# A change to a kernel

A Trainium2 kernel in raw Bass for eight cores. Each change is traced through the code before it is run; then its result is given, and at the end why.

## The inputs

From the reference program:

~~~python
D_MODEL = 1024
BATCH = 8
SEQ = 2048
DEPTH = 4
N_MIXERS = 2
N_A = (DEPTH + 1) // 2
N_B = DEPTH // 2
CONV_WIDTH = 31
POOL_WINDOWS = (2, 4, 8, 16)
N_POOL_GROUPS = len(POOL_WINDOWS)
POOL_GROUP = D_MODEL // N_POOL_GROUPS
D_FF = int(math.ceil(8 * D_MODEL / 3 / 256) * 256)
DN_ALPHA = float((2 * DEPTH) ** 0.25)
DN_BETA = float((8 * DEPTH) ** -0.25)
LN_EPS = 1e-5
kernel_name = "hybrid_conformer_conv_multiscale_pool_deepnorm"
def setup_inputs(seed: int = 0) -> dict:
    key = jax.random.key(seed)
    ks = jax.random.split(key, 24)
    f32 = jnp.float32
    D, C = D_MODEL, POOL_GROUP
    nrm = lambda k, shape, s: (jax.random.normal(k, shape, f32) * s).astype(f32)
    return {
        "x": nrm(ks[0], (BATCH, SEQ, D), 1.0),
        "a_w_in": nrm(ks[1], (N_A, D, 2 * D), D ** -0.5),
        "a_b_in": nrm(ks[2], (N_A, 2 * D), 0.01),
        "a_w_dw": nrm(ks[3], (N_A, CONV_WIDTH, 1, D), CONV_WIDTH ** -0.5),
        "a_b_dw": nrm(ks[4], (N_A, D), 0.01),
        "a_ln_g": 1.0 + nrm(ks[5], (N_A, D), 0.01),
        "a_ln_b": nrm(ks[6], (N_A, D), 0.01),
        "a_w_out": nrm(ks[7], (N_A, D, D), DN_BETA * D ** -0.5),
        "a_b_out": nrm(ks[8], (N_A, D), 0.01),
        "p_w": nrm(ks[9], (N_B, N_POOL_GROUPS, C, C), DN_BETA * C ** -0.5),
        "p_b": nrm(ks[10], (N_B, N_POOL_GROUPS, C), 0.01),
        "p_scale": 1.0 + nrm(ks[11], (N_B, D), 0.01),
        "ffn_w_gate": nrm(ks[12], (DEPTH, D, D_FF), D ** -0.5),
        "ffn_w_up": nrm(ks[13], (DEPTH, D, D_FF), D ** -0.5),
        "ffn_w_down": nrm(ks[14], (DEPTH, D_FF, D), DN_BETA * D_FF ** -0.5),
        "ln1_g": 1.0 + nrm(ks[15], (DEPTH, D), 0.01),
        "ln1_b": nrm(ks[16], (DEPTH, D), 0.01),
        "ln2_g": 1.0 + nrm(ks[17], (DEPTH, D), 0.01),
        "ln2_b": nrm(ks[18], (DEPTH, D), 0.01),
    }
~~~

## The kernel

This version passes the check below. Parts that the changes do not touch are left out, as marked.

~~~python
import contextlib
import numpy as np
import concourse.bass as bass
import concourse.mybir as mybir
from concourse.bass_utils import run_bass_kernel_spmd
F32 = mybir.dt.float32
BF16 = mybir.dt.bfloat16
AF = mybir.ActivationFunctionType
ALU = mybir.AluOpType
D = 1024
SEQ = 2048
NB = 8
DEPTH = 4
DFF = 2816
NJ = DFF // 128
HJ = NJ // 2
KW = 31
ALPHA = float((2 * DEPTH) ** 0.25)
EPS = 1e-5
NT = 512
NP = 2 * NT
# ... lines 22 to 28 stand in the diff
POOL_W = (2, 4, 8, 16)
SELF_WIN = 1000000000
class Sched:
    ENGS = ("pe", "act", "dve", "pool", "sp")
    DMA_LAT = 4.0
    DMA_RATE = 280.0e3
    SEM_LAT = 0.3
    TABLE = 1.28
    SLACK = {"pe": 0.25, "act": 0.1, "dve": 0.1, "pool": 0.0, "sp": 0.0}
    def __init__(self):
# ... lines 39 to 41 left out
        self.last_w = {}
        self.readers = {}
# ... lines 44 to 46 left out
        self.boost = 0.0
    def op(self, eng, fn, reads=(), writes=(), dma=None, dur=0.7, size=0, boost=0.0, table=None, lat=0.0):
        self.items.append((eng, fn, tuple(reads), tuple(writes), dma, dur, size, boost + self.boost, table, lat))
    def plan(self):
        n = len(self.items)
        preds = [set() for _ in range(n)]
        last_w, readers = {}, {}
        for i, it in enumerate(self.items):
# ... lines 55 to 74 left out
        for i in range(n - 1, -1, -1):
            it = self.items[i]
            tail = 0.0
            for s in succs[i]:
                same = self.items[s][0] == it[0] and it[4] is None
# ... lines 80 to 90 left out
        table = None
        order = []
        self.when = [0.0] * n
        while len(order) < n:
# ... lines 95 to 110 left out
            if it[8] is not None:
                if it[8] != table:
                    fin += self.TABLE
                table = it[8]
# ... lines 115 to 118 left out
            for s in succs[i]:
                same = self.items[s][0] == e and it[4] is None
                ready[s] = max(ready[s], fin + (0.0 if same else self.SEM_LAT))
# ... lines 122 to 124 left out
        self.order = order
        for i in order:
            self.commit(self.items[i])
    def commit(self, item):
        eng, fn, reads, writes, dma = item[:5]
        idx = len(self.ops[eng])
        deps = []
        for r in reads:
# ... lines 133 to 141 stand in the diff
                if pidx < idx - SELF_WIN or eng == "pe":
                    continue
            if self.seen[eng].get(sk, 0) >= val:
                continue
            if need.get(sk, 0) < val:
                need[sk] = val
        for sk, val in need.items():
            self.seen[eng][sk] = val
        if dma is None:
# ... lines 151 to 153 left out
        else:
            self.semkeys.add(dma)
            self.dcnt[dma] = self.dcnt.get(dma, 0) + 1
            tick = (dma, 16 * self.dcnt[dma], eng, idx, True)
            inc = (dma, 16)
# ... lines 159 to 165 left out
    def final_wait(self, eng, keys):
        need = {}
        for k in keys:
            t = self.last_w.get(k)
            cands = list(self.readers.get(k, ()))
            if t is not None:
                cands.append(t)
            for (sk, val, *_r) in cands:
                if need.get(sk, 0) < val:
                    need[sk] = val
        self.ops[eng].append((list(need.items()), None, None))
def _columns():
    at = {}
    n = 0
    def add(name, width):
        nonlocal n
        at[name] = n
        n += width
    add("g1", 8 * DEPTH)
# ... lines 185 to 199 stand in the diff
    at["raw"] = n
    for l in range(2):
        add(f"hb{l}", 16)
        add(f"sa{l}", 8)
    add("ag1", 8 * DEPTH)
    add("ab1", 8 * DEPTH)
    add("ag2", 8 * DEPTH)
    add("ab2", 8 * DEPTH)
    at["end"] = n
    return at
COL = _columns()
def build(layers):
    nc = bass.Bass("TRN2", target_bir_lowering=False)
    def dram(name, shape, kind="ExternalInput", dt=F32):
        return nc.dram_tensor(name, list(shape), dt, kind=kind).ap()
# ... lines 215 to 226 stand in the diff
        def sb(name, shape, dt=F32):
            return es.enter_context(nc.sbuf_tensor("sb_" + name, list(shape), dt))
        R = sb("R", [128, 8, SEQ])
        xT = sb("xT", [128, 2, 8, NP], BF16)
# ... lines 231 to 237 stand in the diff
        lnS = sb("lnS", [128, 2, NT])
        lnQ = sb("lnQ", [128, 2, NT])
        lnX = sb("lnX", [128, 2, NT])
        sgF = sb("sgF", [128, 2, NT])
# ... lines 242 to 247 stand in the diff
        Yb = Y[:].bitcast(BF16)
# ... lines 249 to 255 stand in the diff
            return cst[:, o:o + n]
        def RK(c, q, part=None):
            if q < 3:
                return [("R", c, q)]
            return [("R", c, q, p) for p in ((0, 1) if part is None else (part,))]
        def rq(c, q):
            return R[:, c, q * NT:(q + 1) * NT]
        PE_MM = 0.218
        DV = 0.72
        BOOST = 1000.0
        EVICT = 5000.0
# ... lines 267 to 274 stand in the diff
                                                  op0=ALU.mult),
                 reads=[("C0",)], writes=[("CD", name)], dur=0.2, boost=9 * BOOST)
        def consts():
            for l in range(2):
                derive(f"hb{l}", 16, f"bin{l}", 0.5)
                derive(f"sa{l}", 8, f"scale{l}", 1.0 / ALPHA)
            for k in ("1", "2"):
                derive("ag" + k, 8 * DEPTH, "g" + k, ALPHA)
                derive("ab" + k, 8 * DEPTH, "b" + k, ALPHA)
            S.op("dve", lambda e: e.tensor_tensor(out=col("ab2", 8, 8), in0=col("ab2", 8, 8),
                                                  in1=col("bout1", 0, 8), op=ALU.add),
                 reads=[("C0",), ("CD", "ab2")], writes=[("CD", "ab2")], dur=0.2, boost=8 * BOOST)
            for l in range(2):
                o = 16 * l
                S.op("dve", lambda e, l=l: e.tensor_tensor(out=fx[:, 0, 8 * l:8 * l + 8],
                                                           in0=col(f"scale{l}", 0, 8),
                                                           in1=col(f"pb{l}", 0, 8), op=ALU.mult),
                     reads=[("C0",)], writes=[("FX", 0)], dur=0.2, boost=8 * BOOST)
# ... lines 293 to 296 left out
        def flip(k, n=2):
            v = flips.get(k, 0)
            flips[k] = v + 1
            return v % n
        class Ring:
# ... lines 302 to 305 left out
            def load(self, after=()):
                if self.loaded >= len(self.seq):
                    return
                slot = self.loaded % self.depth
                ap, width = self.seq[self.loaded][1:]
                self.loaded += 1
                S.op("pool", lambda e: e.dma_start(out=self.buf[:, slot, 0:width], in_=ap), reads=after,
                     writes=[(self.name, slot)], dma=f"d_{self.name}{slot}", dur=0.6, size=128 * width * 4,
                     boost=EVICT if self.name == "WF" else 0.0)
            def get(self, tag):
                assert self.seq[self.asked][0] == tag, (self.seq[self.asked][0], tag)
                slot = self.asked % self.depth
                self.asked += 1
                return slot
        order = []
        for L in layers:
# ... lines 322 to 325 left out
        for pr, L in order:
# ... lines 327 to 335 left out
        for pr, L in order:
# ... lines 337 to 354 left out
        hT32 = hT[:].bitcast(F32)
        def sums(st):
            if st in (0, 1):
                return (lnS[:, st, :], lnQ[:, st, :], [("LS", st, 0), ("LS", st, 1)], [("LQ", st, 0), ("LQ", st, 1)])
            if st == 2:
                return (hT32[:, 8, :], hT32[:, 9, :], [("HT", 8, 0), ("HT", 8, 1)], [("HT", 9, 0), ("HT", 9, 1)])
            p = st[1]
            return (lnS[:, 1, p * NH:(p + 1) * NH], lnQ[:, 1, p * NH:(p + 1) * NH], [("LS", 1, p)], [("LQ", 1, p)])
        def width(st):
            return NH if isinstance(st, tuple) else NT
        def tt(n):
            return DV if n == NT else 0.42
        def ln_acc(st, c, z, zkeys, z_first=None):
            s_, q_, sk, qk = sums(st)
            n = width(st)
            if c == 0:
                S.op("act", lambda e: e.activation(out=q_, in_=z, func=AF.Square),
                     reads=zkeys, writes=qk, dur=0.65)
                return
            i = flip("lnX")
            S.op("act", lambda e: e.activation(out=lnX[:, i, 0:n], in_=z, func=AF.Square),
                 reads=zkeys, writes=[("LX", i)], dur=0.65)
            if c == 1:
                z0, k0 = z_first
                S.op("dve", lambda e: e.tensor_tensor(out=s_, in0=z0, in1=z, op=ALU.add),
                     reads=list(k0) + list(zkeys), writes=sk, dur=tt(n))
            else:
                S.op("dve", lambda e: e.tensor_tensor(out=s_, in0=s_, in1=z, op=ALU.add),
# ... lines 383 to 388 stand in the diff
            n = width(st)
            def mm(e):
                e.matmul(ps[:, bm, 0:n], onesm, s_, start=True, stop=True)
                return e.matmul(ps[:, bq, 0:n], onesm, q_, start=True, stop=True)
            S.op("pe", mm, reads=sk + qk + [("C0",)], writes=[("PS", bm), ("PS", bq)], dur=1.75 * n / NT)
            i = flip("lnX")
            S.op("act", lambda e: e.activation(out=lnX[:, i, 0:n], in_=ps[:, bm, 0:n], func=AF.Square),
                 reads=[("PS", bm)], writes=[("LX", i)], dur=0.65)
            S.op("act", lambda e: e.activation(out=s_, in_=ps[:, bm, 0:n], func=AF.Copy),
                 reads=[("PS", bm)], writes=sk, dur=0.65)
            S.op("dve", lambda e: e.tensor_tensor(out=q_, in0=ps[:, bq, 0:n], in1=lnX[:, i, 0:n], op=ALU.subtract),
                 reads=[("PS", bq), ("LX", i)], writes=qk, dur=tt(n))
            S.op("act", lambda e: e.activation(out=q_, in_=q_, func=AF.Ln, bias=EPS, scale=1.0),
                 reads=qk, writes=qk, dur=0.7, table="exp")
            S.op("act", lambda e: e.activation(out=q_, in_=q_, func=AF.Exp, scale=-0.5),
                 reads=qk, writes=qk, dur=0.7, table="exp", boost=2 * EVICT)
            for c in range(8):
                z, zk = tiles[c]
                S.op("dve", lambda e, z=z: e.tensor_tensor(out=z, in0=z, in1=s_, op=ALU.subtract),
                     reads=list(zk) + sk, writes=zk, dur=tt(n))
                S.op("dve", lambda e, z=z: e.tensor_tensor(out=z, in0=z, in1=q_, op=ALU.mult),
                     reads=list(zk) + qk, writes=zk, dur=tt(n))
                out(c)
# ... lines 412 to 421 left out
        def to_R(c, q, g, b, keys, part=None):
# ... lines 423 to 428 left out
            S.op("act", lambda e: e.activation(out=R[:, c, lo:hi], in_=R[:, c, lo:hi], func=AF.Identity, bias=b,
                                               scale=g),
                 reads=RK(c, q, part) + [("C0",)] + keys, writes=RK(c, q, part), dur=0.86 if part is None else 0.5)
        def ln1_out(q, L):
            def out(c):
                to_xT(c, q, col("g1", 8 * L + c), col("b1", 8 * L + c))
                to_R(c, q, col("ag1", 8 * L + c), col("ab1", 8 * L + c), [("CD", "ag1"), ("CD", "ab1")])
            return out
        def ln2_out(q, L, part=None):
            lo, hi = span(q, part)
            def out(c):
                if L == DEPTH - 1:
                    to_R(c, q, col("g2", 8 * L + c), col("b2", 8 * L + c), [], part)
                    if c % 2 == 1:
                        S.op("sp", lambda e: e.dma_start(
                            out=y_d[c - 1:c + 1, :, lo:hi].rearrange("c p t -> p c t"),
                            in_=R[:, c - 1:c + 1, lo:hi]),
                            reads=RK(c - 1, q, part) + RK(c, q, part), writes=[("Y_D", c, q, part)],
                            dma=f"d_y{q}_{part}_{c}", dur=0.7, size=(hi - lo) * 1024)
                    return
                if L % 2 == 1:
                    to_xT(c, q, col("g2", 8 * L + c), col("b2", 8 * L + c))
                to_R(c, q, col("ag2", 8 * L + c), col("ab2", 8 * L + c), [("CD", "ag2"), ("CD", "ab2")])
            return out
        def ln2(q, L, st, banks, part=None):
            tiles = r_tiles(q, part)
# ... lines 455 to 457 left out
        def ffn_stage(pr, L):
            def bank():
                return flip("fb", 4)
            def down(c, h, w, wk, part=None):
# ... lines 462 to 466 left out
                def mm(e):
                    ins = None
                    for jj in range(HJ):
                        ins = e.matmul(ps[:, b, 0:n], w[:, jj * 128:(jj + 1) * 128], hT[:, jj, at:at + n],
                                       start=(jj == 0), stop=(jj == HJ - 1))
                    return ins
# ... lines 473 to 477 left out
            def up(hf, jj, h, slot):
                bg, bu = bank(), bank()
                def mm(e, off, b):
                    ins = None
                    for k in range(8):
                        ins = e.matmul(ps[:, b, :], wF[:, slot, off + k * 128:off + (k + 1) * 128],
                                       xT[:, pr, k, h * NT:(h + 1) * NT], start=(k == 0), stop=(k == 7))
                    return ins
                xk = [("XT", pr, c, h) for c in range(8)]
                S.op("pe", lambda e: mm(e, 0, bg), reads=[("WF", slot)] + xk,
                     writes=[("PS", bg), ("FSEQ",)], dur=8 * PE_MM)
                S.op("pe", lambda e: mm(e, 1024, bu), reads=[("WF", slot)] + xk,
                     writes=[("PS", bu), ("FSEQ",)], dur=8 * PE_MM)
                i = flip("sgF")
                S.op("act", lambda e: e.activation(out=sgF[:, i, :], in_=ps[:, bg, :], func=AF.Silu),
                     reads=[("PS", bg)], writes=[("SG", i)], dur=0.65, table="silu", boost=EVICT)
                S.op("dve", lambda e: e.tensor_tensor(out=hT[:, jj, h * NT:(h + 1) * NT], in0=ps[:, bu, :],
                                                      in1=sgF[:, i, :], op=ALU.mult),
                     reads=[("PS", bu), ("SG", i)], writes=[("HT", jj, h)], dur=DV, boost=EVICT)
            for hf in range(2):
                if (pr, L) == LAST and hf == 1:
                    held = []
                    for c in range(8):
                        if c < 5:
                            lo = c * HJ * 128
                            w = xT[:, 0].rearrange("p k n -> p (k n)")[:, lo:lo + HJ * 128]
                            ks = [("XT", 0, k, h) for k in range(lo // NP, (lo + HJ * 128 - 1) // NP + 1)
                                  for h in range(2)]
# ... lines 506 to 512 stand in the diff
                    for h in range(2):
                        for jj in range(HJ):
                            up(hf, jj, h, ringF.get(("gu", pr, L, hf, jj)))
                            ringF.load()
                        for part in ((None,) if h == 0 else (0, 1)):
                            for c in range(8):
                                down(c, h, *held[c], part)
                    continue
                apart = (pr, L) == order[0] and hf == 0
                for hs in ((0,), (1,)) if apart else ((0, 1),):
                    for jj in range(HJ):
                        slot = ringF.get(("gu", pr, L, hf, jj))
                        for h in hs:
                            up(hf, jj, h, slot)
                        ringF.load()
                for c in range(8):
                    slot = ringF.get(("d", pr, L, hf, c))
                    for h in range(2):
                        down(c, h, wF[:, slot, 0:HJ * 128], [("WF", slot)])
# ... lines 532 to 540 stand in the diff
            bv, bg = bk["in"]
            def mm(e, off, b):
                ins = None
                for k in range(8):
                    ins = e.matmul(ps[:, b, :], wM[:, slot, off + k * 128:off + (k + 1) * 128],
                                   xT[:, pr, k, h * NT:(h + 1) * NT], start=(k == 0), stop=(k == 7))
                return ins
            xk = [("XT", pr, k, h) for k in range(8)]
            S.op("pe", lambda e: mm(e, 0, bv), reads=[("WM", slot)] + xk, writes=[("PS", bv)], dur=8 * PE_MM)
            S.op("pe", lambda e: mm(e, 1024, bg), reads=[("WM", slot)] + xk, writes=[("PS", bg)], dur=8 * PE_MM)
            S.op("act", lambda e: e.activation(out=vbt[:], in_=ps[:, bv, :], func=AF.Identity,
                                               bias=col(f"hb{l}", c), scale=0.5),
                 reads=[("PS", bv), ("CD", f"hb{l}")], writes=[("VB",)], dur=0.74)
            S.op("act", lambda e: e.activation(out=tgt[:], in_=ps[:, bg, :], func=AF.Tanh,
# ... lines 555 to 564 stand in the diff
            i = flip("x4", NX4)
            b = bk["cv"]
            y, yk = yt[0][c], yt[2][c]
            if L == 0 and q < 2:
                wt = wF[:, c // 2, (c % 2) * 1024:(c % 2 + 1) * 1024].rearrange("p (m k) -> p m k", k=32)
                wk = [("WF", c // 2)]
            else:
                iw = flip("w4")
                wt = w4[:, iw, :, :]
# ... lines 574 to 612 stand in the diff
                if c % 2 == 0:
                    slot = ringM.get(("out", q, L, c // 2))
                b = bk["o"][c % 2]
                def mm(e, b=b, slot=slot, c=c):
# ... lines 617 to 630 stand in the diff
        def pool_head(q, L):
            S.op("dve", lambda e: e.tensor_copy(out=xh[:, q % 2, :, :], in_=R[:, :, (q + 1) * NT - PP:(q + 1) * NT]),
                 reads=[k for c in range(8) for k in RK(c, q)], writes=[("XH", q % 2)], dur=0.25)
            W = NT + PP
            for g in range(4):
                w = POOL_W[g]
                i = g % 2
# ... lines 638 to 644 stand in the diff
                    S.op("dve", lambda e, t=t, cs=cs: e.tensor_copy(out=t[:, :, 0:PP], in_=xh[:, (q - 1) % 2, cs, :]),
                         reads=[("XH", (q - 1) % 2)], writes=pk, dur=0.2)
                S.op("act", lambda e, t=t, cs=cs: e.activation(
                    out=t[:, :, PP:W], in_=R[:, cs, q * NT:(q + 1) * NT], func=AF.Copy),
                    reads=rk + pk, writes=pk, dur=1.1)
                n = W
                sh = 1
                for _ in range(g + 1):
                    n -= sh
                    S.op("dve", lambda e, t=t, n=n, sh=sh: e.tensor_tensor(
                        out=t[:, :, 0:n], in0=t[:, :, 0:n], in1=t[:, :, sh:sh + n], op=ALU.add),
                        reads=pk, writes=pk, dur=1.28)
                    sh *= 2
                o = PP - (w - 1)
                yk = [("Y", 2 * g), ("Y", 2 * g + 1)]
                S.op("dve", lambda e, t=t, cs=cs, o=o, w=w: e.scalar_tensor_tensor(
                    out=Yb[:, cs, 0:NT], in0=t[:, :, o:o + NT], scalar=1.0 / w,
                    in1=R[:, cs, q * NT:(q + 1) * NT], op0=ALU.mult, op1=ALU.subtract),
# ... lines 663 to 671 left out
        def pool_out(q, L, st, banks):
            l = L // 2
            tiles = r_tiles(q)
            slot = ringM.get(("p", q, L))
            for c in range(8):
                b = 6 + c % 2
                g, m = divmod(c, 2)
                def mm(e, b=b, g=g, m=m):
                    ins = None
                    for kk in range(2):
                        o = ((g * 2 + m) * 2 + kk) * 128
                        ins = e.matmul(ps[:, b, :], wM[:, slot, o:o + 128], Yb[:, 2 * g + kk, 0:NT],
                                       start=(kk == 0), stop=(kk == 1))
                    return ins
# ... lines 686 to 695 left out
        def first_load(q, eng="sp", after=()):
            for cp in range(4):
                S.op(eng, lambda e, cp=cp: e.dma_start(
# ... lines 699 to 701 left out
                    boost=BOOST * (4 - q))
        def first_cast(q):
            pr, h = divmod(q, 2)
            for c in range(8):
# ... lines 706 to 708 left out
                S.op("dve", lambda e, c=c: e.tensor_scalar(out=rq(c, q), in0=rq(c, q), scalar1=ALPHA,
                                                           scalar2=col("bout0", c), op0=ALU.mult, op1=ALU.add),
                     reads=[*RK(c, q), ("C0",)], writes=[*RK(c, q)], dur=0.5)
        def mixer_stage(pr, L):
            q0, q1 = 2 * pr, 2 * pr + 1
            def ins(c, qs, first):
                slot = ringM.get(("in", L, c))
                for q in qs:
                    conv_in(q, L, c, slot, first if q == 0 else USUAL)
                ringM.load()
            if L == 0 and pr == 0:
                first_cast(q0)
                first_cast(q1)
                for c in range(8):
                    ins(c, (q0, q1), FREE)
                    if c in (3, 5):
                        q = 2 if c == 3 else 3
                        first_load(q, "pool", [("UD", L, c, q0)])
                        first_cast(q)
                    if c >= 2:
# ... lines 729 to 734 stand in the diff
                        ins(c, (2, 3), USUAL)
                    conv_taps(q1, L, c, USUAL, Y_OWN)
                for _ in range(NWF):
                    ringF.load()
                conv_out(q0, L, FREE, Y_HT)
                for c in range(EARLY_IN, NEXT_IN):
                    ins(c, (2, 3), USUAL)
                conv_mid(q1, L, USUAL, Y_OWN)
                conv_out(q1, L, USUAL, Y_OWN)
                for c in range(NEXT_IN, 8):
                    ins(c, (2, 3), USUAL)
            elif L % 2 == 0:
                if L:
                    ln2(q0, L - 1, 0, (6, 7))
                    ln2(q1, L - 1, 1, (6, 7))
                    for c in range(8):
                        ins(c, (q0, q1), USUAL)
                for q in (q0, q1):
                    for c in range(8):
                        conv_taps(q, L, c, USUAL, Y_OWN)
                    conv_mid(q, L, USUAL, Y_OWN)
                    conv_out(q, L, USUAL, Y_OWN)
            else:
                ln2(q0, L - 1, 0, (4, 5))
                ln2(q1, L - 1, 1, (4, 5))
                pool_head(q0, L)
                pool_out(q0, L, 0, (4, 5))
                pool_head(q1, L)
                pool_out(q1, L, 1, (4, 5))
        for q in range(2):
            first_load(q)
        consts()
# ... lines 767 to 772 stand in the diff
            S.boost = 0.0
            ffn_stage(pr, L)
        S.boost = MIX
        ln2(0, DEPTH - 1, 0, (4, 5))
        ln2(1, DEPTH - 1, 1, (4, 5))
        ln2(2, DEPTH - 1, 0, (6, 7))
        ln2(3, DEPTH - 1, (1, 0), (4, 5), 0)
        ln2(3, DEPTH - 1, (1, 1), (6, 7), 1)
        S.plan()
        S.final_wait("sp", [("Y_D", c, q, p) for q in range(4) for c in (1, 3, 5, 7)
                            for p in ((None,) if q < 3 else (0, 1))])
        sems = {k: es.enter_context(nc.semaphore(f"s_{k}")) for k in sorted(S.semkeys)}
# ... lines 785 to 789 left out
            def matmul(self, *a, **k):
                r = self.e.matmul(*a, **k)
                if self.first is None:
                    self.first = r
                return r
        def run(name, e):
            for waits, fn, inc in S.ops[name]:
                waits = list(waits)
# ... lines 798 to 800 left out
                for sk, val in waits:
                    e.wait_ge(sems[sk], val)
                if fn is not None:
                    if name == "pe":
                        px = FirstIns(e)
                        ins = fn(px)
                        first = px.first
                    else:
                        ins = fn(e)
# ... lines 810 to 812 left out
                    ins.then_inc(sems[inc[0]], inc[1])
        @block.tensor
        def _(e):
            run("pe", e)
        @block.scalar
        def _(e):
            run("act", e)
        @block.vector
        def _(e):
            run("dve", e)
        @block.gpsimd
        def _(e):
            run("pool", e)
        @block.sync
        def _(e):
            run("sp", e)
    return nc
def _cols8(v):
    return np.asarray(v, np.float32).reshape(-1, 128).T
def _prep(inputs, layers):
# ... lines 833 to 859 stand in the diff
        wu = f(inputs["ffn_w_up"][L]).reshape(8, 128, NJ, 128).transpose(2, 1, 0, 3).reshape(NJ, 128, 1024)
        m[f"wgu{L}"] = np.ascontiguousarray(np.concatenate([wg, wu], axis=2))
        wd = f(inputs["ffn_w_down"][L]).reshape(2, HJ, 128, 8, 128).transpose(0, 3, 2, 1, 4)
        m[f"wd{L}"] = np.ascontiguousarray(wd).reshape(16, 128, HJ * 128)
# ... lines 864 to 870 stand in the diff
            m[f"wp{L}"] = np.ascontiguousarray(wp).reshape(128, 2048)
    return m
_CACHE = {}
def _get_nc(layers):
    key = tuple(layers)
    if key not in _CACHE:
        _CACHE[key] = build(list(layers))
    return _CACHE[key]
def _run(inputs, x, layers):
    common = _prep(inputs, layers)
    nc = _get_nc(layers)
    in_maps = []
    for b in range(NB):
        mm = dict(common)
        mm["x"] = np.ascontiguousarray(x[b].T).reshape(8, 128, SEQ)
        in_maps.append(mm)
    res = run_bass_kernel_spmd(nc, in_maps, core_ids=list(range(NB)))
    ys = [np.asarray(r["y"], dtype=np.float32).reshape(D, SEQ).T for r in res.results]
    return np.ascontiguousarray(np.stack(ys, axis=0))
# ... lines 890 to 892 left out
~~~

## The check

Each version is built for the chip and then run in the instruction-level simulator with its race detector on. The run must end, and the outputs must be finite and agree with the reference within bounds. A version can fail by a data race, a semaphore race, a deadlock, NaN or inf, wrong values, a read of memory that it has not written, or a refusal by the build. The simulator fills memory that was never written with NaN and refuses most reads of bytes that still belong to an earlier tile.

## Change 1, to the kernel above

~~~diff
--- before.py
+++ after.py
@@ -22,7 +22,7 @@
 NH = NT // 2
 UP = 32
 PP = 16
-XW = NT + 28
+XW = NH + 12
 NWF = 4
 NWM = 3
 NX4 = 3
@@ -133,9 +133,10 @@
             if r in self.last_w:
                 deps.append(self.last_w[r])
         for w in writes:
-            if w in self.last_w:
+            if self.readers.get(w):
+                deps.extend(self.readers[w])
+            elif w in self.last_w:
                 deps.append(self.last_w[w])
-            deps.extend(self.readers.get(w, ()))
         need = {}
         for (sk, val, peng, pidx, pdma) in deps:
             if (not pdma) and peng == eng and dma is None:
@@ -185,15 +186,15 @@
     add("b1", 8 * DEPTH)
     add("g2", 8 * DEPTH)
     add("b2", 8 * DEPTH)
-    add("sel", 32)
+    add("sel", 16)
     add("ones", 128)
+    add("same", 128)
     add("invc", 16)
     for l in range(2):
         add(f"bin{l}", 16)
-        add(f"lag{l}", 256)
-        add(f"bdw{l}", 8)
-        add(f"lng{l}", 8)
-        add(f"lnb{l}", 8)
+        add(f"bdw{l}", 16)
+        add(f"lng{l}", 16)
+        add(f"lnb{l}", 16)
         add(f"bout{l}", 8)
         add(f"scale{l}", 8)
         add(f"pb{l}", 8)
@@ -215,12 +216,13 @@
     x_d = dram("x", [8, 128, SEQ])
     y_d = dram("y", [8, 128, SEQ], kind="ExternalOutput")
     cst_d = dram("cst", [128, COL["raw"]])
+    lag_d = dram("lag", [2, 128, 512])
     wgu_d = {L: dram(f"wgu{L}", [NJ, 128, 2048]) for L in layers}
     wd_d = {L: dram(f"wd{L}", [16, 128, HJ * 128]) for L in layers}
     win_d = {L: dram(f"win{L}", [8, 128, 2048]) for L in (0, 2)}
     wout_d = {L: dram(f"wout{L}", [4, 128, 2048]) for L in (0, 2)}
     wp_d = {L: dram(f"wp{L}", [128, 2048]) for L in (1, 3)}
-    ud = {L: dram(f"ud{L}", [8, 128, SEQ], kind="Internal", dt=BF16) for L in (0, 2)}
+    ud = {L: dram(f"ud{L}", [2, 8, 128, SEQ // 2], kind="Internal", dt=BF16) for L in (0, 2)}
     S = Sched()
     es = contextlib.ExitStack()
     with es:
@@ -231,7 +233,7 @@
         hT = sb("hT", [128, HJ, NP], BF16)
         wF = sb("wF", [128, NWF, 2048], BF16)
         wM = sb("wM", [128, NWM, 2048], BF16)
-        x4 = sb("x4", [128, NX4, 4, XW], BF16)
+        x4 = sb("x4", [128, NX4, 8, XW], BF16)
         w4 = sb("w4", [128, 2, 32, 32], BF16)
         ust = sb("ust", [128, 3, NT], BF16)
         Y = sb("Y", [128, 8, NT])
@@ -242,6 +244,7 @@
         vbt = sb("vbt", [128, NT])
         tgt = sb("tgt", [128, NT])
         cst = sb("cst", [128, COL["end"]])
+        lag = sb("lag", [128, 2, 512], BF16)
         xh = sb("xh", [128, 2, 8, PP])
         fx = sb("fx", [128, 2, 16])
         ps = es.enter_context(nc.psum_tensor("ps", [128, 8, NT], F32))
@@ -249,7 +252,8 @@
         pw = x4[:, 0:2].rearrange("p i g w -> p (i g w)").bitcast(F32).rearrange(
             "p (i c w) -> p i c w", i=2, c=2)
         onesm = cst[:, COL["ones"]:COL["ones"] + 128]
-        sel32 = cst[:, COL["sel"]:COL["sel"] + 32]
+        samem = cst[:, COL["same"]:COL["same"] + 128]
+        sel16 = cst[:, COL["sel"]:COL["sel"] + 16]
         invc = cst[:, COL["invc"]:COL["invc"] + 16]
         def col(name, i=0, n=1):
             o = COL[name] + i
@@ -267,8 +271,11 @@
         MIX = 200.0
         EARLY_IN = 5
         NEXT_IN = 7
+        def load_lags(l, after):
+            S.op("pool", lambda e: e.dma_start(out=lag[:, l, :], in_=lag_d[l]), reads=after, writes=[("LAG", l)],
+                 dma=f"d_lag{l}", dur=0.6, size=262144)
         S.op("sp", lambda e: e.dma_start(out=cst[:, 0:COL["raw"]], in_=cst_d), writes=[("C0",)],
-             dma="d_cst", size=480000, dur=0.6, boost=3.5 * BOOST)
+             dma="d_cst", size=128 * 4 * COL["raw"], dur=0.6, boost=3.5 * BOOST)
         def derive(name, n, src, mul, plus=None):
             dst = col(name, 0, n)
             S.op("dve", lambda e: e.tensor_scalar(out=dst, in0=col(src, 0, n), scalar1=mul, scalar2=None,
@@ -383,6 +390,39 @@
                      reads=sk + list(zkeys), writes=sk, dur=tt(n))
             S.op("dve", lambda e: e.tensor_tensor(out=q_, in0=q_, in1=lnX[:, i, 0:n], op=ALU.add),
                  reads=qk + [("LX", i)], writes=qk, dur=tt(n))
+        def phase_finish(st, tiles, banks, out):
+            bm, bq = banks
+            s_, q_, sk, qk = sums(st)
+            for t, k in ((s_, sk), (q_, qk)):
+                S.op("dve", lambda e, t=t: e.tensor_tensor(out=t[:, 0:NH], in0=t[:, 0:NH], in1=t[:, NH:NT],
+                                                           op=ALU.add), reads=k, writes=k, dur=tt(NH))
+            s_, q_ = s_[:, 0:NH], q_[:, 0:NH]
+            def mm(e):
+                e.matmul(ps[:, bm, 0:NH], samem, s_, start=True, stop=True)
+                return e.matmul(ps[:, bq, 0:NH], samem, q_, start=True, stop=True)
+            S.op("pe", mm, reads=sk + qk + [("C0",)], writes=[("PS", bm), ("PS", bq)], dur=0.9)
+            i = flip("lnX")
+            S.op("act", lambda e: e.activation(out=lnX[:, i, 0:NH], in_=ps[:, bm, 0:NH], func=AF.Square),
+                 reads=[("PS", bm)], writes=[("LX", i)], dur=0.45)
+            S.op("act", lambda e: e.activation(out=s_, in_=ps[:, bm, 0:NH], func=AF.Copy),
+                 reads=[("PS", bm)], writes=sk, dur=0.45)
+            S.op("dve", lambda e: e.tensor_tensor(out=q_, in0=ps[:, bq, 0:NH], in1=lnX[:, i, 0:NH],
+                                                  op=ALU.subtract),
+                 reads=[("PS", bq), ("LX", i)], writes=qk, dur=tt(NH))
+            S.op("act", lambda e: e.activation(out=q_, in_=q_, func=AF.Ln, bias=EPS, scale=1.0),
+                 reads=qk, writes=qk, dur=0.45, table="exp")
+            S.op("act", lambda e: e.activation(out=q_, in_=q_, func=AF.Exp, scale=-0.5),
+                 reads=qk, writes=qk, dur=0.45, table="exp", boost=2 * EVICT)
+            sw = s_.unsqueeze(1).to_broadcast([128, 2, NH])
+            qw = q_.unsqueeze(1).to_broadcast([128, 2, NH])
+            for c in range(8):
+                z, zk = tiles[c]
+                zw = z.rearrange("p (b n) -> p b n", b=2)
+                S.op("dve", lambda e, zw=zw: e.tensor_tensor(out=zw, in0=zw, in1=sw, op=ALU.subtract),
+                     reads=list(zk) + sk, writes=zk, dur=DV)
+                S.op("dve", lambda e, zw=zw: e.tensor_tensor(out=zw, in0=zw, in1=qw, op=ALU.mult),
+                     reads=list(zk) + qk, writes=zk, dur=DV)
+                out(c)
         def ln_finish(st, tiles, banks, out):
             bm, bq = banks
             s_, q_, sk, qk = sums(st)
@@ -506,7 +546,7 @@
                         else:
                             k = 2 * (c - 5)
                             w = Yb[:, k:k + 2, :].rearrange("p k n -> p (k n)")[:, 0:HJ * 128]
-                            ks = [("Y", k), ("Y", k + 1)]
+                            ks = [("Y", k), ("YD", k), ("Y", k + 1), ("YD", k + 1)]
                         S.op("pool", lambda e, w=w, c=c: e.dma_start(out=w, in_=wd_d[L][hf * 8 + c]),
                              writes=ks, dma=f"d_held{c}", dur=0.6, size=128 * HJ * 128 * 4)
                         held.append((w, ks))
@@ -532,9 +572,10 @@
                     ringF.load()
         USUAL = {"in": (4, 5), "cv": 6, "o": (6, 7), "ln": (6, 7), "st": 0, "st1": 1}
         FREE = {"in": (0, 1), "cv": 2, "o": (2, 3), "ln": (2, 3), "st": 2, "st1": 2}
-        Y_OWN = ([Y[:, c, :] for c in range(8)], [Yb[:, c, 0:NT] for c in range(8)], [[("Y", c)] for c in range(8)])
-        Y_HT = ([hT32[:, c, :] for c in range(8)], [hT[:, c, 0:NT] for c in range(8)],
-                [[("HT", c, 0), ("HT", c, 1)] for c in range(8)])
+        Y_OWN = ([Y[:, c, :] for c in range(8)], [Yb[:, c, :] for c in range(8)],
+                 [[("Y", c), ("YD", c)] for c in range(8)], "d_yo")
+        Y_HT = ([hT32[:, c, :] for c in range(8)], [hT[:, c, :] for c in range(8)],
+                [[("HT", c, 0), ("HT", c, 1)] for c in range(8)], "d_yh")
         def conv_in(q, L, c, slot, bk):
             l = L // 2
             pr, h = divmod(q, 2)
@@ -555,10 +596,14 @@
                                                bias=col(f"hb{l}", 8 + c), scale=0.5),
                  reads=[("PS", bg), ("CD", f"hb{l}")], writes=[("TG",)], dur=0.74, table="silu")
             i = flip("ust", 3)
-            S.op("dve", lambda e: e.scalar_tensor_tensor(out=ust[:, i, :], in0=tgt[:], scalar=1.0, in1=vbt[:],
-                                                         op0=ALU.add, op1=ALU.mult),
+            S.op("dve", lambda e: e.scalar_tensor_tensor(
+                out=ust[:, i, :].rearrange("p (f n) -> p n f", f=2),
+                in0=tgt[:].rearrange("p (n f) -> p n f", f=2), scalar=1.0,
+                in1=vbt[:].rearrange("p (n f) -> p n f", f=2), op0=ALU.add, op1=ALU.mult),
                  reads=[("TG",), ("VB",)], writes=[("US", i)], dur=DV)
-            S.op("sp", lambda e: e.dma_start(out=ud[L][c, :, q * NT:(q + 1) * NT], in_=ust[:, i, :]),
+            S.op("sp", lambda e: e.dma_start(
+                out=ud[L][:, c, :, q * NH:(q + 1) * NH].rearrange("f p n -> p f n"),
+                in_=ust[:, i, :].rearrange("p (f n) -> p f n", f=2)),
                  reads=[("US", i)], writes=[("UD", L, c, q)], dma=f"d_us{i}", dur=0.45, size=131072, lat=1.0)
         def conv_taps(q, L, c, bk, yt):
             l = L // 2
@@ -574,39 +619,53 @@
                 wk = [("W4", iw)]
             if not (L == 0 and q == 1):
                 S.op("dve", lambda e: e.tensor_tensor(
-                    out=wt, in0=sel32.unsqueeze(1).to_broadcast([128, 32, 32]),
-                    in1=col(f"lag{l}", 32 * c, 32).unsqueeze(2).to_broadcast([128, 32, 32]), op=ALU.mult),
-                    reads=[("C0",)], writes=wk, dur=1.25)
+                    out=wt.rearrange("p m (k f) -> p m k f", f=2),
+                    in0=sel16.unsqueeze(1).unsqueeze(3).to_broadcast([128, 32, 16, 2]),
+                    in1=lag[:, l, 64 * c:64 * c + 64].rearrange("p (m f) -> p m f", f=2).unsqueeze(2).to_broadcast(
+                        [128, 32, 16, 2]), op=ALU.mult),
+                    reads=[("C0",), ("LAG", l)], writes=wk, dur=1.25)
             if q == 0:
-                S.op("dve", lambda e: e.memset(x4[:, i, :, 0:32], 0.0), writes=[("X4", i, s) for s in range(4)],
+                S.op("dve", lambda e: e.memset(x4[:, i, :, 0:16], 0.0), writes=[("X4", i, s) for s in range(8)],
                      dur=0.15)
-            for s in range(4):
-                o = q * NT - 28 - s
+            for s in range(8):
+                f, o = s // 4, q * NH - 12 - s % 4
                 z = max(0, -o)
-                src = ud[L][c, :, o + z:o + XW].rearrange("(g p) w -> p g w", g=4)
-                S.op("sp", lambda e, s=s, z=z, src=src: e.dma_start(out=x4[s * 32:(s + 1) * 32, i, :, z:XW],
+                src = ud[L][f, c, :, o + z:o + XW].rearrange("(g p) w -> p g w", g=8)
+                S.op("sp", lambda e, s=s, z=z, src=src: e.dma_start(out=x4[s * 16:(s + 1) * 16, i, :, z:XW],
                                                                     in_=src),
                      reads=[("UD", L, c, q)] + ([("UD", L, c, q - 1)] if q else []), writes=[("X4", i, s)],
-                     dma=f"d_x4_{i}_{s}", dur=0.55, size=138240, lat=3.0)
+                     dma=f"d_x4_{i}", dur=0.55, size=68608, lat=3.0)
             def mm(e):
                 ins = None
-                for m in range(8):
-                    for g in range(4):
-                        ins = e.matmul(ps[g * 32:(g + 1) * 32, b, :], wt[:, m * 4 + g, :],
-                                       x4[:, i, g, 28 - 4 * m:28 - 4 * m + NT], start=(m == 0), stop=(m == 7))
+                for h in range(2):
+                    for m in range(4):
+                        for g in range(4):
+                            ins = e.matmul(ps[g * 32:(g + 1) * 32, b, h * NH:(h + 1) * NH], wt[:, m * 8 + 2 * g + h, :],
+                                           x4[:, i, 2 * g + h, 12 - 4 * m:12 - 4 * m + NH],
+                                           start=(m == 0), stop=(m == 3))
                 return ins
-            S.op("pe", mm, reads=[("X4", i, s) for s in range(4)] + wk, writes=[("PS", b)], dur=1.9)
-            S.op("act", lambda e: e.activation(out=y, in_=ps[:, b, :], func=AF.Identity,
-                                               bias=col(f"bdw{l}", c), scale=1.0),
-                 reads=[("PS", b), ("C0",)], writes=yk, dur=0.74)
+            S.op("pe", mm, reads=[("X4", i, s) for s in range(8)] + wk, writes=[("PS", b)], dur=1.1)
+            for h in range(2):
+                S.op("act", lambda e, h=h: e.activation(out=y[:, h * NH:(h + 1) * NH], in_=ps[:, b, h * NH:(h + 1) * NH],
+                                                        func=AF.Identity, bias=col(f"bdw{l}", 2 * c + h), scale=1.0),
+                     reads=[("PS", b), ("C0",)], writes=yk[h:h + 1], dur=0.48)
             ln_acc(bk["st"], c, y, yk, (yt[0][0], yt[2][0]))
         def conv_mid(q, L, bk, yt):
             l = L // 2
             def out(c):
-                S.op("act", lambda e: e.activation(out=yt[1][c], in_=yt[0][c], func=AF.Silu,
-                                                   bias=col(f"lnb{l}", c), scale=col(f"lng{l}", c)),
-                     reads=yt[2][c] + [("C0",)], writes=yt[2][c], dur=0.86, table="silu")
-            ln_finish(bk["st"], [(yt[0][c], yt[2][c]) for c in range(8)], bk["ln"], out)
+                y, yb, (tk, dk) = yt[0][c], yt[1][c], yt[2][c]
+                for h in range(2):
+                    S.op("act", lambda e, h=h: e.activation(
+                        out=yb[:, h * NH:(h + 1) * NH], in_=y[:, h * NH:(h + 1) * NH], func=AF.Silu,
+                        bias=col(f"lnb{l}", 2 * c + h), scale=col(f"lng{l}", 2 * c + h)),
+                        reads=[tk, ("C0",)] if h == 0 else [tk, dk, ("C0",)], writes=[tk], dur=0.5, table="silu")
+                step = yb.ap[0][0]
+                for f in range(2):
+                    src = bass.AP(yb.tensor, yb.offset + f * step, [[2 * step, 64], [NH, 2], [1, NH]])
+                    S.op("sp", lambda e, f=f, src=src: e.dma_start(
+                        out=yb[:, NT + f * NH:NT + (f + 1) * NH], in_=src),
+                        reads=[tk], writes=[dk], dma=f"{yt[3]}{c}_{f}", dur=0.55, size=65536)
+            phase_finish(bk["st"], [(yt[0][c], yt[2][c]) for c in range(8)], bk["ln"], out)
         def conv_out(q, L, bk, yt):
             tiles = r_tiles(q)
             for c in range(8):
@@ -617,14 +676,15 @@
                     ins = None
                     for k in range(8):
                         o = (c % 2) * 1024 + k * 128
-                        ins = e.matmul(ps[:, b, :], wM[:, slot, o:o + 128], yt[1][k], start=(k == 0), stop=(k == 7))
+                        ins = e.matmul(ps[:, b, :], wM[:, slot, o:o + 128], yt[1][k][:, NT:NP], start=(k == 0), stop=(k == 7))
                     return ins
-                S.op("pe", mm, reads=[("WM", slot)] + [k for ks in yt[2] for k in ks], writes=[("PS", b)],
+                S.op("pe", mm, reads=[("WM", slot)] + [ks[1] for ks in yt[2]], writes=[("PS", b)],
                      dur=8 * PE_MM)
                 if c % 2 == 1:
                     ringM.load()
-                S.op("dve", lambda e, b=b, c=c: e.tensor_tensor(out=rq(c, q), in0=rq(c, q), in1=ps[:, b, :],
-                                                                op=ALU.add),
+                rv = rq(c, q).rearrange("p (n f) -> p n f", f=2)
+                S.op("dve", lambda e, b=b, rv=rv: e.tensor_tensor(
+                    out=rv, in0=rv, in1=ps[:, b, :].rearrange("p (f n) -> p n f", f=2), op=ALU.add),
                      reads=[("PS", b), *RK(c, q)], writes=[*RK(c, q)], dur=DV)
                 ln_acc(bk["st1"], c, tiles[c][0], tiles[c][1], tiles[0])
             ln_finish(bk["st1"], tiles, bk["ln"], ln1_out(q, L))
@@ -638,7 +698,7 @@
                 t = pw[:, i, :, :]
                 cs = slice(2 * g, 2 * g + 2)
                 rk = [*RK(2 * g, q), *RK(2 * g + 1, q)]
-                pk = [("X4", i, s) for s in range(4)]
+                pk = [("X4", i, s) for s in range(8)]
                 if q == 0:
                     S.op("dve", lambda e, t=t: e.memset(t[:, :, 0:PP], 0.0), writes=pk, dur=0.2)
                 else:
@@ -729,6 +789,7 @@
                         conv_taps(q0, L, c - 2, FREE, Y_HT)
                 for c in (6, 7):
                     conv_taps(q0, L, c, FREE, Y_HT)
+                load_lags(1, [("UD", 0, 7, 1)])
                 conv_mid(q0, L, FREE, Y_HT)
                 for c in range(8):
                     if c < EARLY_IN:
@@ -767,6 +828,7 @@
         ringM.load()
         ringM.load([("R", 4, 0), ("R", 6, 0)])
         ringM.load([("R", 2, 1)])
+        load_lags(0, [("R", 6, 0)])
         for pr, L in order:
             S.boost = MIX
             mixer_stage(pr, L)
@@ -833,27 +895,40 @@
     f = lambda a: np.ascontiguousarray(np.asarray(a, dtype=np.float32))
     m = {}
     cst = np.zeros((128, COL["raw"]), np.float32)
+    lags = np.zeros((2, 128, 512), np.float32)
     def put(name, v):
         cst[:, COL[name]:COL[name] + v.shape[1]] = v
     put("g1", _cols8(f(inputs["ln1_g"]).reshape(-1)))
     put("b1", _cols8(f(inputs["ln1_b"]).reshape(-1)))
     put("g2", _cols8(f(inputs["ln2_g"]).reshape(-1)))
     put("b2", _cols8(f(inputs["ln2_b"]).reshape(-1)))
-    put("sel", np.tile(np.eye(32, dtype=np.float32), (4, 1)))
+    put("sel", np.tile(np.eye(16, dtype=np.float32), (8, 1)))
     put("ones", np.full((128, 128), 1.0 / D, np.float32))
+    put("same", np.tile(np.eye(2, dtype=np.float32) / D, (64, 64)))
     put("invc", np.tile(1.0 / np.arange(1, 17, dtype=np.float32), (128, 1)))
     for l in range(2):
         put(f"bin{l}", _cols8(inputs["a_b_in"][l]))
-        lag = np.zeros((32, D), np.float32)
-        lag[0:KW] = f(inputs["a_w_dw"][l])[::-1, 0, :]
-        put(f"lag{l}", lag.reshape(8, 4, 8, 4, 32).transpose(1, 4, 2, 0, 3).reshape(128, 256))
-        put(f"bdw{l}", _cols8(inputs["a_b_dw"][l]))
-        put(f"lng{l}", _cols8(inputs["a_ln_g"][l]))
-        put(f"lnb{l}", _cols8(inputs["a_ln_b"][l]))
+        taps = np.zeros((33, D), np.float32)
+        taps[1:KW + 1] = f(inputs["a_w_dw"][l])[::-1, 0, :]
+        lag = np.zeros((2, 4, 16, 8, 4, 8, 2), np.float32)
+        for par in range(2):
+            for s in range(4):
+                for j in range(4):
+                    for ph in range(2):
+                        k = ph - par + 2 * (4 * j + s)
+                        lag[par, s, :, :, j, :, ph] = taps[k + 1].reshape(8, 8, 16).transpose(2, 0, 1)
+        lags[l] = lag.reshape(128, 512)
+        def halves(v):
+            v = np.asarray(v, np.float32).reshape(8, 4, 2, 16).transpose(1, 3, 0, 2)
+            return np.repeat(v.reshape(64, 16), 2, axis=0)
+        put(f"bdw{l}", halves(inputs["a_b_dw"][l]))
+        put(f"lng{l}", halves(inputs["a_ln_g"][l]))
+        put(f"lnb{l}", halves(inputs["a_ln_b"][l]))
         put(f"bout{l}", _cols8(inputs["a_b_out"][l]))
         put(f"scale{l}", _cols8(inputs["p_scale"][l]))
         put(f"pb{l}", _cols8(f(inputs["p_b"][l]).reshape(-1)))
     m["cst"] = cst
+    m["lag"] = lags
     for L in layers:
         l = L // 2
         wg = f(inputs["ffn_w_gate"][L]).reshape(8, 128, NJ, 128).transpose(2, 1, 0, 3).reshape(NJ, 128, 1024)
@@ -864,7 +939,7 @@
         if L % 2 == 0:
             win = f(inputs["a_w_in"][l]).reshape(8, 128, 2, 8, 128).transpose(3, 1, 2, 0, 4)
             m[f"win{L}"] = np.ascontiguousarray(win).reshape(8, 128, 2048)
-            wo = f(inputs["a_w_out"][l]).reshape(8, 128, 4, 2, 128).transpose(2, 1, 3, 0, 4)
+            wo = f(inputs["a_w_out"][l]).reshape(8, 4, 2, 16, D).transpose(0, 1, 3, 2, 4).reshape(8, 128, 4, 2, 128).transpose(2, 1, 3, 0, 4)
             m[f"wout{L}"] = np.ascontiguousarray(wo).reshape(4, 128, 2048)
         else:
             wp = f(inputs["p_w"][l]).reshape(4, 2, 128, 2, 128).transpose(2, 0, 3, 1, 4)
~~~

### Trace

1. The diff, hunk by hunk.
- `XW = NH + 12` = 268.
- `commit`: a write depends on a key's readers if there are any, else on its last writer.
- Columns: `sel` 16, new `same` 128, `lag` gone, `bdw/lng/lnb` 16 wide.
- DRAM: new `lag_d`; `ud` split in two phases of 1024.
- SBUF: `x4` [128,3,8,268], new bf16 `lag` [128,2,512]. Views `samem`, `sel16`; helper `load_lags`.
- `phase_finish`: new statistics on 256 columns, two banks.
- - Held weights also claim `("YD",k)`; `Y_OWN` gains second keys, and `Y_OWN`/`Y_HT` gain a semaphore prefix.
- `conv_in` stores `ust` phase-major. `conv_taps`: 8 DMAs on one semaphore `d_x4_{i}`, 32 matmuls, two evictions.
- `conv_mid`: two Silu halves, two SBUF-to-SBUF DMAs. `conv_out` reads `NT:NP` and un-permutes.
- Pool keys widen to 8; `_prep` follows the layout.

2. `commit`. Can a write escape its last writer? A reader takes `deps.append(self.last_w[r])`, so waiting on that reader covers the writer. PE skips only its own earlier work, and the Trainium skill's PSUM page states that matmuls start and complete in program order. If there is no reader, `elif w in self.last_w` applies. The clearing of readers on a write is in left-out lines 159 to 165. The shown dependence code works on per-version readers, and no printed line shows otherwise.

3. `d_x4_{i}`. Eight DMAs add 128 per round. Does anyone wait on a part of it? The matmul reads all eight keys and takes the largest value: 128 in round 1, 256 in round 2, 128k in round k. A DMA of round k+1 writes a key whose reader is the round-k matmul, so it waits on PE and not on 16·(8k+s+1). At q = 0 the memset waits on the PE readers, and the DMA then waits on the memset. All eight DMAs of a round are issued after the former round was fully counted. The new `commit` rule is what removes the partial wait; pool writes into `x4` meet the same PE readers. Closed.

4. Contents of `x4`. For s = 0, q = 0: o = −12, z = 12, columns 12:268 come from 0:256. For s = 3: o = −15, z = 15, source 0:253. The memset zeroes 0:16, covering every z. For s = 7: f = 1, o as for s = 3, partitions 112:128. At q = 3, s = 3: source 753:1021, written by q = 2 and q = 3, both in `reads`. Matmul columns for m = 0 are 12:268, and for m = 3 are 0:256. All are written.

5. Tap arithmetic. Input index is n − 4m − s4 in phase par, output time 2n + ph, so the lag is ph − par + 2(4m + s4), matching `k`. It runs −1..31; `taps[0]` and `taps[32]` are zero, and lag 0 finds the last tap. Column order c·64 + (j·8+g)·2 + ph meets `64 * c`, `m * 8 + 2 * g + h` and `(k f)`. Output partition is 32g + 2k + ph for channel (2g+h)·16 + k.

6. PSUM flags. Does the h = 1 start clear an unfinished h = 0 group? The Trainium skill's PSUM page says a first matmul clears its bank over the quadrants it writes. With h outermost, all m of h = 0 are finished before h = 1 starts; only bits are cleared, not data. Both evictions are readers of `("PS", b)`, so the next write waits for both.

7. Weight build operands: `sel16` broadcast and `lag` broadcast are both [128,32,16,2], three free dimensions. `lag` is loaded by Pool with a float32-to-bf16 cast, which is legal there. `load_lags(0, ...)` precedes the loop and `load_lags(1, ...)` precedes L = 2, and taps read `("LAG", l)`.

8. `phase_finish`. Halves h = 0 and 1 of a partition share phase and time, so adding 0:256 to 256:512 is right. `samem` sums 64 equal-parity partitions: 64 · 8 chunks · 2 halves = 1024 channels, scaled 1/D. Broadcast [128,2,256] matches `zw`. `halves` yields row (16g+k)·2+ph, column 2c+h, as the biases use.

9. `conv_mid` overlap. Key `tk` covers bytes 0:1024 of a chunk, `dk` 1024:2048. Silu h = 0 reads 0:1024 and writes 0:512. Silu h = 1 reads 1024:2048 and writes 512:1024, bytes that h = 0 reads. Is it ordered? h = 1 reads `tk`, last written by h = 0, and ACT waits on itself because `SELF_WIN` is huge. DMA f = 0 reads `tk` after h = 1, and writes `dk` after its reader h = 1. DMA f = 1 waits for f = 0 through `dk`, so PE's wait on f = 1 covers both. The next write of `tk` has both DMAs as readers.

10. That DMA's operands. Source [64,2,256] starts at partition f with step 2 in dim 0; the destination is [128,256], both 32768 elements in order. Row 2i+h gets channel (2g+h)·16+k, which the `wo` transpose matches. Dim 0 alone selects partitions, so the addressing rule holds. Whether the builder takes unequal shapes, and a `bass.AP` on the tensor of a bitcast view, is not settled by a printed line; the element step is taken from `yb.ap` itself. Some doubt remains.

11. Other users of Y. Pool writes `Yb[:, cs, 0:NT]`, bytes 0:1024, key `("Y", c)` alone: consistent. Held weights span both halves and claim both keys. `hT32` rows 8 and 9 hold sums outside rows 0..7. `pw` becomes 2·2·536 fp32; W = 528 fits, each i inside one slot.

12. Space in bytes per partition: R 65536, xT 32768, hT 22528, wF 16384, wM 12288, x4 12864, w4 4096, ust 3072, Y 16384, four LN/SG buffers 16384, vbt and tgt 4096, cst 768 columns 3072, lag 2048, xh 1024, fx 128. Total 212672 against about 212,800: about 150 spare, up 544 from 212128. It fits.

13. `conv_in` and `conv_out`. `ust` is [f, n] and the store lands at `ud[f, c, p, q*256+n]`. PSUM column f·256+n is added to time 2n+f of R. Both agree.

14. Weighing. No ordering, arithmetic or coverage fault was found. The riskiest new access is the partition-interleaving DMA with in-place Silu, closed by `reads=[tk], writes=[dk]`; the main doubt is a refusal over its shapes. A pass is the forecast.

Verdict before the run: it passes the check (chance of passing: 80 in 100).

### Result

The version passed the check.

## Why change 1 passed

A near version failed with a semaphore race:

~~~text
SemaphoreRace: SP (I-19380) waits for semaphore $138 s_d_x4_0 >= 272, which can be met by SP (I-19351) (incremented it to 272) and also by SP (I-19358) (incremented it to 384): on hardware the wait may pass after either.
~~~

From that version to this one:

~~~diff
--- before.py
+++ after.py
@@ -134,7 +134,8 @@
                 deps.append(self.last_w[r])
         for w in writes:
-            if w in self.last_w:
+            if self.readers.get(w):
+                deps.extend(self.readers[w])
+            elif w in self.last_w:
                 deps.append(self.last_w[w])
-            deps.extend(self.readers.get(w, ()))
         need = {}
         for (sk, val, peng, pidx, pdma) in deps:
@@ -789,4 +790,5 @@
                 for c in (6, 7):
                     conv_taps(q0, L, c, FREE, Y_HT)
+                load_lags(1, [("UD", 0, 7, 1)])
                 conv_mid(q0, L, FREE, Y_HT)
                 for c in range(8):
@@ -828,5 +830,4 @@
         ringM.load([("R", 2, 1)])
         load_lags(0, [("R", 6, 0)])
-        load_lags(1, [("UD", 0, 7, 1)])
         for pr, L in order:
             S.boost = MIX
~~~

The change was most likely to break at the shared semaphore. All eight loads of a round use `dma=f"d_x4_{i}"`, so a round adds 8 · 16 = 128, and a partial count does not identify one load.

In the near version a write always took `self.last_w[w]` and also the readers. The reported wait is 272 = 2 · 128 + 16, the first load of the slot's third round. 384 = 3 · 128 is the end of that round. I-19351 to I-19358 are eight ids, likely the loads s = 0 to 7. The waiter is likely the next `("X4", 0, 0)` load in the first q = 1 round on slot 0. There no memset stands between, so the last writer is a DMA. The message gives the rule: the wait may pass after either increment.

The new branch `if self.readers.get(w): deps.extend(self.readers[w])` leaves that wait out. The reader is the matmul, whose `reads=[("X4", i, s) for s in range(8)]` makes it wait for the full 128 per round. So the order is kept through PE, and only full counts are awaited.

The Trainium skill's DMA page supports the rule: when DMAs in flight share a semaphore, an intermediate value does not say which data landed. The near version's readers also held that load back, so harm to its data was not run.

The trace in hindsight. The forecast was right. Step 3 decided it: it saw the danger of a partial wait, gave 128 per round and credited the new `commit` rule, which the near version's message and the diff bear out. Its formula for that wait is false by one round: with rounds counted from 1, `16·(8k+s+1)` is the count that the round k+1 load itself reaches, while the former writer's count is 16·(8(k − 1) + s + 1), which gives 272 for k = 3 and s = 0. The conclusion does not depend on it. Step 2 rested on left-out lines for the clearing of readers. Step 10 left open whether the builder takes the unequal DMA shapes and the `bass.AP` on a bitcast view; the pass settles that for the build and simulator, not for a chip. The space sum of step 12 recounts to 212672 bytes, about 150 below the limit of about 212,800.

To carry over. When several DMAs in flight are put on one semaphore, list every wait on it, including those for rewriting a buffer, and check that each wants the whole group's count, or that every increment it does not count is ordered after the wait or after the increments it counts. A writer that waits for a recorded reader may drop its wait on the former writer where that reader has already waited for that full count.
